# A change to a kernel

A Trainium2 kernel in raw Bass. Each change is traced through the code before it is run; then its result is given, and at the end why.

## The inputs

From the reference program:

~~~python
D_MODEL = 1024
BATCH = 1
SEQ = 512
DEPTH = 1
ATTN_HEADS = 8
ATTN_KV_HEADS = 2
HEAD_DIM = 64
ATTN_WIDTH = ATTN_HEADS * HEAD_DIM
WINDOW = 128
ATTN_BLOCK = 128
N_BUCKETS = 32
MAX_DISTANCE = 128
SSD_HEADS = 8
SSD_HEAD_DIM = 64
SSD_INNER = SSD_HEADS * SSD_HEAD_DIM
SSD_STATE = 128
SSD_GROUPS = 2
SSD_CONV = 4
SSD_CHUNK = 128
MIX_WIDTH = ATTN_WIDTH + SSD_INNER
PEER_HEADS = 8
N_KEYS = 128
N_EXPERTS = N_KEYS * N_KEYS
PEER_KEY_DIM = 256
PEER_HALF = PEER_KEY_DIM // 2
PEER_TOPK = 16
PEER_BLOCK = 128
EPS = 1e-6
KV_COLS = ATTN_KV_HEADS * HEAD_DIM
XBC_COLS = SSD_INNER + 2 * SSD_GROUPS * SSD_STATE
OFF_K = ATTN_WIDTH
OFF_V = OFF_K + KV_COLS
OFF_Z = OFF_V + KV_COLS
OFF_XBC = OFF_Z + SSD_INNER
OFF_DT = OFF_XBC + XBC_COLS
IN_COLS = OFF_DT + SSD_HEADS
kernel_name = 'hymba_swa_ssd_peer_block'
_drawn_inputs = setup_inputs
def setup_inputs(seed: int = 0) -> dict:
    key = jax.random.key(seed)
    ks = jax.random.split(key, 20)
    f32 = jnp.float32
    nrm = lambda k, shape, scale: (jax.random.normal(k, shape, f32) * scale)
    dt0 = jnp.exp(jax.random.uniform(ks[5], (DEPTH, SSD_HEADS), f32)
                  * (math.log(0.1) - math.log(0.001)) + math.log(0.001))
    return {
        'x': nrm(ks[0], (BATCH, SEQ, D_MODEL), 1.0),
        'norm_mix': 1.0 + nrm(ks[1], (DEPTH, D_MODEL), 0.05),
        'w_in': nrm(ks[2], (DEPTH, D_MODEL, IN_COLS), D_MODEL ** -0.5),
        'conv_w': nrm(ks[3], (DEPTH, SSD_CONV, XBC_COLS), SSD_CONV ** -0.5),
        'conv_b': nrm(ks[4], (DEPTH, XBC_COLS), 0.02),
        'dt_bias': dt0 + jnp.log(-jnp.expm1(-dt0)),
        'a_log': jnp.log(jax.random.uniform(ks[6], (DEPTH, SSD_HEADS), f32, 1.0, 16.0)),
        'd_skip': 1.0 + nrm(ks[7], (DEPTH, SSD_HEADS), 0.1),
        'ssd_norm_w': 1.0 + nrm(ks[8], (DEPTH, SSD_INNER), 0.05),
        'attn_sinks': nrm(ks[9], (DEPTH, ATTN_HEADS), 1.0),
        'w_out': nrm(ks[10], (DEPTH, MIX_WIDTH, D_MODEL), MIX_WIDTH ** -0.5),
        'rel_bias': nrm(ks[11], (N_BUCKETS, ATTN_HEADS), 0.5),
        'norm_ffn': 1.0 + nrm(ks[12], (DEPTH, D_MODEL), 0.05),
        'w_query': nrm(ks[13], (DEPTH, D_MODEL, PEER_HEADS * PEER_KEY_DIM), D_MODEL ** -0.5),
        'sub_keys1': nrm(ks[14], (DEPTH, N_KEYS, PEER_HALF), PEER_HALF ** -0.5),
        'sub_keys2': nrm(ks[15], (DEPTH, N_KEYS, PEER_HALF), PEER_HALF ** -0.5),
        'expert_down': nrm(ks[16], (DEPTH, N_EXPERTS, D_MODEL), D_MODEL ** -0.5),
        'expert_up': nrm(ks[17], (DEPTH, N_EXPERTS, D_MODEL), PEER_HEADS ** -0.5),
        'norm_final': 1.0 + nrm(ks[18], (D_MODEL,), 0.05),
    }
def setup_inputs(seed=0):
    import zlib
    import numpy as np
    out = dict(_drawn_inputs(seed))
    spreads = {}
    factors = {'attn_sinks': 3.907}
    for name, (base, spread) in spreads.items():
        noise = np.random.default_rng([zlib.crc32(name.encode()), seed]).standard_normal(out[name].shape)
        drawn = base * np.exp(spread * noise) if base else spread * noise
        out[name] = __import__('jax').numpy.asarray(drawn.astype(out[name].dtype))
    for name, factor in factors.items():
        out[name] = (out[name] * factor).astype(out[name].dtype)
    return out
~~~

## The kernel

This version passes the check below. Parts that the changes do not touch are left out, as marked.

~~~python
import math
from contextlib import ExitStack
import numpy as np
import concourse.bass as bass
from concourse import mybir
ALU = mybir.AluOpType
ACT = mybir.ActivationFunctionType
AX = mybir.AxisListType
F32 = mybir.dt.float32
I32 = mybir.dt.int32
U32 = mybir.dt.uint32
P = 128
D = 1024
KT = D // P
SEQ = 512
NT = SEQ // P
HEADS, KV_HEADS, HD = 8, 2, 64
WINDOW = 128
N_BUCKETS, MAX_DISTANCE = 32, 128
SH, SP, SN, SG = 8, 64, 128, 2
SR = SH // SG
CONV = 4
XBC = SH * SP + 2 * SG * SN
NXB = XBC // P
PH, NK, TOPK = 8, 128, 16
# ... lines 26 to 28 left out
NEG = -1e30
LOWEST = -3.0e38
LW = 3 * P
# ... lines 32 to 36 left out
def layer(nc, x, w_in_blocks, w_dt, norm_mix, conv_w, conv_b, dt_bias, a_log, d_skip, ssd_norm_w, sinks, w_out,
          rel_bias, bucket_line, norm_ffn, w_query, keys1_t, keys2_t, expert_down, expert_up, norm_final, out):
    line_dram = nc.dram_tensor("line_scratch", (P, HEADS * LW), F32, kind="Internal").ap()
    with ExitStack() as ctx:
        def sb(name, shape, dt=F32):
            return ctx.enter_context(nc.sbuf_tensor(name, shape, dt))
        SEMS = {}
        def sem(name):
            if name not in SEMS:
                SEMS[name] = ctx.enter_context(nc.semaphore(name))
            return SEMS[name]
        arena = sb("arena", [P, 24 * D])
        arena2 = sb("arena2", [P, 6 * D])
        wq = sb("wq", [P, KT, PH * 2 * P])
        h = sb("h", [P, NT, D])
        def slot(i, n=1, of=arena):
            return of[:, i * D:(i + n) * D]
# ... lines 54 to 60 left out
        v_sb = arena[:, 23 * D:23 * D + NT * P].rearrange("p (t c) -> p t c", t=NT)
        wo = slot(0, 8).rearrange("p (k c) -> p k c", k=KT)
        bias = slot(0, 2, arena2).rearrange("p (h k) -> p h k", h=HEADS)
# ... lines 64 to 70 stand in the diff
        xend = slot(10)[:, 0:512]
        bnat = slot(10)[:, 512:768]
        cbT = slot(10)[:, 768:1024]
        decay = slot(11).rearrange("p (g c) -> p g c", g=SG)
        mix = slot(12)
        mixT = slot(13).rearrange("p (k t) -> p k t", k=KT)
        y1 = arena[:, 23 * D + 512:24 * D]
# ... lines 78 to 80 left out
        xn2 = slot(16, 2).rearrange("p (b c) -> p b c", b=2)
        xn2T = slot(18).rearrange("p (k t) -> p k t", k=KT)
# ... lines 83 to 92 left out
        part = one[:, 704:736].rearrange("p (s k) -> p s k", s=2)
        pick = one[:, 736:752]
        score = slot(21, 2).rearrange("p (j n) -> p j n", j=2 * PH)
        hit = slot(23)[:, 0:512].rearrange("p (s k a) -> p s k a", s=2, k=TOPK)
# ... lines 97 to 102 stand in the diff
        gate = keep[:, 256:512].rearrange("p (b m) -> p b m", b=2)
# ... lines 104 to 110 stand in the diff
        wmix = sb("wmix", [P, KT])
        early = slot(2, 1, arena2)
        w_dt_sb = early[:, 0:64].rearrange("p (k c) -> p k c", k=KT)
        cw = early[:, 64:96].rearrange("p (w j) -> p w j", w=CONV)
        cb = early[:, 96:104]
        rb = sb("rb", [N_BUCKETS + 1, HEADS])
        hrow = sb("hrow", [P, 4, SH])
        ss = sb("ss", [P, 16])
        dtv = sb("dtv", [P, 8, NT * SH])
        sm = sb("sm", [P, 12, SH])
# ... lines 121 to 124 left out
        iota16 = keep[:, 856:872]
        iota16i = sb("iota16i", [P, TOPK], I32)
        inow = keep[:, 768:784].bitcast(I32).rearrange("p (b i) -> p b i", b=2)
        gnow, pre, gel = (keep[:, 784 + 16 * i:800 + 16 * i].rearrange("p (b i) -> p b i", b=2) for i in range(3))
        sq = sb("sq", [P, 8])
        actv = sb("actv", [P, 2, GROUP])
        ps = [ctx.enter_context(nc.psum_tensor(f"ps{i}", [P, 512], F32)) for i in range(8)]
        PT = (4, 7, 0, 1)
        block = ctx.enter_context(nc.Block())
        def link(eng, ins, name, count):
            count[name] = count.get(name, 0) + 1
            ins.then_inc(sem(name), 1)
            eng.wait_ge(sem(name), count[name])
        LOADS = {}
        def tile_steps(eng, t, iteration, middle=lambda t, n: None):
            with eng.Fori(0, 3) as r:
                iteration(t, r)
            middle(t + 1, 0)
            iteration(t, 3)
            middle(t + 1, 1)
            with eng.Fori(4, 6) as r:
                iteration(t, r)
            middle(t + 1, 2)
            iteration(t, 6)
            iteration(t, 7)
        @block.sync
        def _(sp):
            for t in range(NT):
                sp.dma_start(h[:, t, :], x[0, t * P:(t + 1) * P, :]).then_inc(sem(f"x_in{t}"), 16)
                if t == 0:
                    sp.dma_start(buckets, bucket_line).then_inc(sem("line_in"), 16)
                    sp.dma_start(rb[0:N_BUCKETS, :], rel_bias).then_inc(sem("line_in"), 16)
                    sp.dma_start(wmix[:], norm_mix).then_inc(sem("wmix_in"), 16)
            for b in range(NBLK):
                if b >= RING:
                    sp.wait_ge(sem("block_used"), b - RING + 1)
                sp.dma_start(ring[:, b % RING], w_in_blocks[b].rearrange("p (k c) -> p k c", k=KT)
                             ).then_inc(sem(f"ring{b % RING}"), 16)
                if b == 2:
                    sp.dma_start(cw, conv_w).then_inc(sem("conv_in"), 16)
                    sp.dma_start(cb, conv_b).then_inc(sem("conv_in"), 16)
                if b == 3:
                    sp.dma_start(w_dt_sb, w_dt.rearrange("p (k c) -> p k c", k=KT)).then_inc(sem("wdt_in"), 16)
# ... lines 168 to 183 stand in the diff
            sp.dma_start(w_fin, norm_final.to_broadcast([P, D])).then_inc(sem("wffn_in"), 16)
            for t in range(NT):
                sp.wait_ge(sem("final_ready"), t + 1)
                sp.dma_start(out[0, t * P:(t + 1) * P, :], xn2[:, t % 2, :]).then_inc(sem(f"stored{t}"), 16)
            for t in range(NT):
                sp.wait_ge(sem(f"stored{t}"), 16)
        @block.gpsimd
# ... lines 191 to 216 stand in the diff
                        gp.nop(nofuse=True)
# ... lines 218 to 229 stand in the diff
        @block.scalar
        def _(act):
            n = {}
            def copy(o, i, name="act_step", func=ACT.Copy, **kw):
                link(act, nc.scalar.activation(o, i, func, **kw), name, n)
# ... lines 235 to 242 stand in the diff
            for n_step, b in enumerate(STEPS):
                act.wait_ge(sem("step_ps"), n_step + 1)
                src = ps[n_step % 4]
                if b == DT:
# ... lines 247 to 254 stand in the diff
                    copy(v_sb, src[:].rearrange("p (t c) -> p t c", t=NT), "proj_out")
                else:
                    copy(zs[:, :, (b - B_Z) * P:(b - B_Z + 1) * P], src[:].rearrange("p (t c) -> p t c", t=NT),
                         "proj_out", ACT.Silu)
                if b == B_K + 3:
                    act.wait_ge(sem("conv_in"), 32)
                    for j in range(NXB):
                        act.wait_ge(sem("conv_done"), j + 1)
                        copy(xconv[:, j, :], xconv[:, j, :], "conv_act", ACT.Silu, bias=cb[:, j:j + 1])
                if b == B_V:
# ... lines 265 to 270 stand in the diff
                    act.wait_ge(sem("y_done"), c)
                copy(sm[:, 0, :], ps[7][:, 0:8], "acum_sb")
                copy(sm[:, 1, :], ps[7][:, 0:8], "decays", ACT.Exp)
                copy(sm[:, 2, :], ps[7][:, 8:16], "decays", ACT.Exp)
                act.wait_ge(sem("to_end"), c + 1)
# ... lines 276 to 286 stand in the diff
                k0 = 0 if c else P
                for hh in range(HEADS):
                    copy(prob[:, hh, k0:], prob[:, hh, k0:], "prob_exp", ACT.Exp, bias=sm[:, 6, hh:hh + 1],
                         accum_out=sm[:, 8, hh:hh + 1])
                copy(sm[:, 9, :], sm[:, 7, :], "prob_exp", ACT.Exp)
                for b in range(4):
                    if c:
                        act.wait_ge(sem("pt_ps"), c + 1)
                        copy(probT[:, b, :], ps[PT[b]][:], "pt_sb")
                    else:
# ... lines 297 to 302 stand in the diff
            def score_keys(t, part):
# ... lines 304 to 325 stand in the diff
            def experts(t, r):
                q = t * PH + r
                if not (t == NT - 1 and isinstance(r, int) and r == PH - 1):
                    exp_gates(q + 1)
                for half in range(2):
                    g = 2 * q + half
                    act.wait_ge(sem("dots"), 8 * g + 16)
                    nc.scalar.activation(gel[:, half], pre[:, half], ACT.Gelu).then_inc(sem("gelu"), 1)
                    act.wait_ge(sem("act_ready"), g + 1)
                    for i in range(GROUP):
# ... lines 336 to 344 stand in the diff
                final = xn2[:, t % 2, :]
                copy(final[:, 0:512], ps[4 + 2 * (t % 2)][:], "fin_sq", ACT.Square, accum_out=ss[:, 12:13])
                copy(final[:, 512:], ps[5 + 2 * (t % 2)][:], "fin_sq", ACT.Square, accum_out=ss[:, 13:14])
        @block.vector
        def _(dve):
            n = {}
            v = nc.vector
            def go(ins, name="dve_step"):
                link(dve, ins, name, n)
            def rms(o, i, width, name):
                cols = o.shape[1]
                m, t = sq[:, 0:cols], sq[:, 4:4 + cols]
                go(v.tensor_scalar(m, i, 1.0 / width, EPS, ALU.mult, ALU.add))
                go(v.tensor_scalar(t.bitcast(I32), m.bitcast(I32), 1, None, ALU.logical_shift_right))
                go(v.tensor_scalar(o.bitcast(I32), t.bitcast(I32), -1.0, float(0x5f3759df), ALU.mult, ALU.add))
                for step in range(3):
                    go(v.tensor_tensor(t, o, m, ALU.mult))
                    go(v.tensor_tensor(t, t, o, ALU.mult))
                    go(v.tensor_scalar(t, t, -0.5, 1.5, ALU.mult, ALU.add))
                    go(v.tensor_tensor(o, o, t, ALU.mult), name if step == 2 else "dve_step")
# ... lines 365 to 372 stand in the diff
                for b in range(2):
                    go(v.tensor_tensor(xnT[:, 4 * b:4 * b + 4, t * P:(t + 1) * P],
                                       ps[2 * (t % 2) + b][:].rearrange("p (k t) -> p k t", k=4),
                                       wmix[:, 4 * b:4 * b + 4].unsqueeze(2).to_broadcast([P, 4, P]), ALU.mult), "xT_sb")
            dve.wait_ge(sem("conv_in"), 32)
            dve.wait_ge(sem("const"), LOADS["const"])
            dve.wait_ge(sem("line_out"), 16)
# ... lines 380 to 386 left out
            dve.wait_ge(sem("proj_out"), NXB + 1)
# ... lines 388 to 403 left out
            go(v.scalar_tensor_tensor(acc, acc, 2.0, s, ALU.mult, ALU.mult))
            go(v.scalar_tensor_tensor(dt, u, 0.0, acc, ALU.max, ALU.add))
            go(v.tensor_tensor(as4(a), as4(dt), br(1), ALU.mult))
# ... lines 407 to 412 stand in the diff
                return z.unsqueeze(2).to_broadcast([P, SH, SP])
            def add_projection(c):
# ... lines 415 to 425 stand in the diff
                for g in range(SG):
                    dve.wait_ge(sem("seg_ps"), SG * c + g + 1)
                    go(v.tensor_tensor(decay[:, g].rearrange("p (r l) -> p r l", r=SR),
                                       ps[2 + g][:].rearrange("p (r l) -> p r l", r=SR),
                                       sm[:, 0, SR * g:SR * g + SR].unsqueeze(2).to_broadcast([P, SR, P]),
                                       ALU.subtract), "seg_sb")
# ... lines 432 to 439 stand in the diff
                if c:
                    go(v.tensor_tensor(heads(y2), heads(ps[5][:]), per_head(sm[:, 1, :]), ALU.mult))
                    go(v.tensor_tensor(y1, y1, y2, ALU.add))
                    go(v.tensor_tensor(heads(state[:]), heads(state[:]), per_head(sm[:, 2, :]), ALU.mult))
                    go(v.tensor_tensor(state[:], state[:], ps[6][:], ALU.add), "state_ready")
                else:
# ... lines 446 to 453 stand in the diff
                    src = ps[b][:].rearrange("p (h k) -> p h k", h=2)
                    go(v.scalar_tensor_tensor(prob[:, 2 * b:2 * b + 2, k0:], src[:, :, k0:], float(HD) ** -0.5,
                                              bias[:, 2 * b:2 * b + 2, k0:], ALU.mult, ALU.add), "score_sb")
                go(v.tensor_reduce(sm[:, 10, :], prob[:, :, k0:], AX.X, ALU.max))
# ... lines 458 to 463 stand in the diff
                go(v.tensor_tensor(sm[:, 11, :], sm[:, 8, :], sm[:, 9, :], ALU.add))
# ... lines 465 to 481 stand in the diff
                v.max_index(where[:, 0:8], vals[:, 0:8], values)
                v.drain()
                v.match_replace(values, vals[:, 0:8], values, LOWEST)
                v.drain()
                v.max(vals[:, 8:16], values)
                v.drain()
                v.max_index(where[:, 8:16], vals[:, 8:16], values)
            def search_halves(r):
                v.drain()
                v.tensor_copy(pair.rearrange("p s n -> p (s n)"),
                              score.rearrange("p j n -> p (j n)")[:, bass.ds(r * 2 * NK, 2 * NK)])
                v.drain()
                for s_ in range(2):
                    top16(pair[:, s_, :], pval[:, s_, :], pidx[:, s_, :])
                v.drain()
                v.tensor_copy(pidf, pidx)
            def search_sums(r, b):
                v.tensor_tensor(sums.rearrange("p (a b) -> p a b", a=TOPK),
                                pval[:, 0, :].unsqueeze(2).to_broadcast([P, TOPK, TOPK]),
                                pval[:, 1, :].unsqueeze(1).to_broadcast([P, TOPK, TOPK]), ALU.add)
                v.drain()
                top16(sums, tval, tpos)
                v.drain()
                v.tensor_scalar(digit[:, 0, :], tpos, 4, None, ALU.logical_shift_right)
                v.tensor_scalar(digit[:, 1, :], tpos, 15, None, ALU.bitwise_and)
                v.drain()
                v.tensor_copy(digf, digit)
                v.drain()
                v.tensor_tensor(hit, digf.unsqueeze(3).to_broadcast([P, 2, TOPK, TOPK]),
                                iota16.unsqueeze(1).unsqueeze(1).to_broadcast([P, 2, TOPK, TOPK]), ALU.is_equal)
                v.drain()
                v.tensor_tensor(hit, hit, pidf.unsqueeze(2).to_broadcast([P, 2, TOPK, TOPK]), ALU.mult)
                v.drain()
                v.tensor_reduce(part, hit, AX.X, ALU.add)
# ... lines 516 to 522 stand in the diff
                v.reciprocal(gsum[:, 1:2], gsum[:, 0:1])
# ... lines 524 to 530 stand in the diff
                settle = (r + 1, t % 2) if not (late and r + 1 >= PH) else (r + 1 - PH, (t + 1) % 2)
                find = (r + 2, t % 2) if not (late and r + 2 >= PH) else (r + 2 - PH, (t + 1) % 2)
# ... lines 533 to 535 left out
                if late and r == PH - 2 and t + 1 < NT:
                    dve.wait_ge(sem("s_sb"), 4 * (t + 2))
                for half in range(2):
                    g = 2 * q + half
                    for i in range(GROUP):
                        dve.wait_ge(sem(f"down{i}"), 16 * g + 16)
                        v.tensor_tensor_reduce(down[:, i, :], down[:, i, :], xn2[:, t % 2, :], 1.0, 0.0,
                                               ALU.mult, ALU.add, pre[:, half, i:i + 1]).then_inc(sem("dots"), 1)
                    dve.wait_ge(sem("gelu"), g + 1)
                    dve.wait_ge(sem("gnow_ready"), g + 1)
                    v.tensor_tensor(actv[:, half], gel[:, half], gnow[:, half], ALU.mult
                                    ).then_inc(sem("act_ready"), 1)
                    if half == 0:
# ... lines 549 to 554 stand in the diff
            def finish(t):
                final = xn2[:, t % 2, :]
                acc = ps[4 + 2 * (t % 2)], ps[5 + 2 * (t % 2)]
                dve.wait_ge(sem("fin_sq"), 2 * t + 2)
                go(v.tensor_tensor(ss[:, 14:15], ss[:, 12:13], ss[:, 13:14], ALU.add))
                rms(ss[:, 15:16], ss[:, 14:15], D, "dve_step")
# ... lines 561 to 577 stand in the diff
            mm = nc.tensor.matmul
            pe.wait_ge(sem("const"), LOADS["const"])
            for t in range(NT):
# ... lines 581 to 583 left out
                for k in range(KT):
                    last = nc.tensor.transpose(ps[2 * (t % 2) + k // 4][:, (k % 4) * P:(k % 4 + 1) * P],
                                               xn[:, t % 2, k * P:(k + 1) * P], ident[:])
                last.then_inc(sem("xT_ps"), 1)
            pe.wait_ge(sem("xT_sb"), 2 * NT)
            for n_step, b in enumerate(STEPS):
                bank = ps[n_step % 4]
                if n_step >= 4:
                    pe.wait_ge(sem("proj_out"), n_step - 3)
                if b == DT:
                    pe.wait_ge(sem("wdt_in"), 16)
                    for t in range(NT):
                        for k in range(KT):
                            last = mm(bank[:, t * SH:(t + 1) * SH], xnT[:, k, t * P:(t + 1) * P], w_dt_sb[:, k, :],
                                      start=(k == 0), stop=(k == KT - 1))
                    last.then_inc(sem("step_ps"), 1)
# ... lines 600 to 602 left out
                if b < B_V:
                    for k in range(KT):
                        last = mm(bank[:], w[:, k, :], xnT[:, k, :], start=(k == 0), stop=(k == KT - 1))
                else:
                    for t in range(NT):
                        for k in range(KT):
                            last = mm(bank[:, t * P:(t + 1) * P], xnT[:, k, t * P:(t + 1) * P], w[:, k, :],
                                      start=(k == 0), stop=(k == KT - 1))
# ... lines 611 to 624 stand in the diff
            a = dtv[:, 7, :]
            def out_projection(c):
                pe.wait_ge(sem("mixT_sb"), 2 * c + 2)
                pe.wait_ge(sem("wo_in"), 16)
                for b in range(2):
                    for k in range(KT):
# ... lines 631 to 636 stand in the diff
                mm(ps[7][:, 0:8], tri[:], ac, start=True, stop=True)
                mm(ps[7][:, 8:16], ones[:], ac, start=True, stop=True).then_inc(sem("acum_ps"), 1)
# ... lines 639 to 642 left out
                for g in range(SG):
                    last = mm(ps[1][:, (2 + g) * P:(3 + g) * P], xconv[:, 4 + g, tc], xconv[:, 6 + g, tc],
                              start=True, stop=True)
                last.then_inc(sem("nat_ps"), 1)
                if c:
# ... lines 648 to 659 stand in the diff
                if c:
                    pe.wait_ge(sem("state_ready"), c)
# ... lines 662 to 668 left out
                pe.wait_ge(sem("lm_ready"), SG * (c + 1))
                for hh in range(SH):
                    last = mm(ps[4][:, hh * SP:(hh + 1) * SP], decay[:, hh // SR, (hh % SR) * P:(hh % SR + 1) * P],
                              xdt[:, hh * SP:(hh + 1) * SP], start=True, stop=True)
                last.then_inc(sem("y_ps"), 1)
                k0 = 0 if c else P
                for hh in range(HEADS):
                    half = slice(HD * (hh // 4), HD * (hh // 4) + HD)
                    last = mm(ps[hh // 2][:, (hh % 2) * 256 + k0:(hh % 2) * 256 + 256],
                              qkT[half, 1 + hh % 4, tc], qkT[half, 0, c * P - P + k0:(c + 1) * P], start=True, stop=True)
                last.then_inc(sem("score_ps"), 1)
                if c:
# ... lines 681 to 687 stand in the diff
                                                   prob[:, hh, kb * P:(kb + 1) * P], ident[:])
                last.then_inc(sem("pt_ps"), 1)
                pe.wait_ge(sem("pt_sb"), 4 * c + 4)
                for hh in range(HEADS):
                    for kb in range(0 if c else 1, 2):
                        i = (hh % 2) * 2 + kb
                        last = mm(ps[2][:, hh * HD:(hh + 1) * HD], probT[:, hh // 2, i * P:(i + 1) * P],
# ... lines 695 to 736 stand in the diff
                    g = t * (SLOTS // GROUP) + 2 * r + half
                    for i in range(GROUP):
                        pe.wait_ge(sem("diag"), 8 * g + i + 1)
                        pe.wait_ge(sem(f"up{i}"), 16 * g + 16)
# ... lines 741 to 748 stand in the diff
                elif t == 0:
                    pe.wait_ge(sem("h_mixed"), NT)
                for b in range(2):
                    mm(ps[4 + 2 * (t % 2) + b][:], ident[:], h[:, t, b * 512:(b + 1) * 512], start=True, stop=False,
                       skip_group_check=True)
# ... lines 754 to 808 left out
~~~

## The check

Each version is built for the chip and then run in the instruction-level simulator with its race detector on. The run must end, and the outputs must be finite and agree with the reference within bounds. A version can fail by a data race, a semaphore race, a deadlock, NaN or inf, wrong values, a read of memory that it has not written, or a refusal by the build. The simulator fills memory that was never written with NaN and refuses most reads of bytes that still belong to an earlier tile. The race detector takes semaphore waits and drains, with what follows from them, as order. Queue order serves between TensorE's matmuls and transposes, except in the row-tile case below; on another engine it does not order a compute instruction's write after an earlier compute instruction's read, whatever the distance. It also counts as data races, when nothing orders them, two engines on one PSUM bank and 32-partition quadrant, reads included; two matmuls from different row tiles of one tiling mode into one bank and quadrant; and two Pool instructions in which different Q7 cores both read or both write the same 16 partitions, the cores being counted from each operand's start partition. A wait on an engine's compute instruction covers its earlier compute instructions. Most reads of SBUF or PSUM bytes last written under another tensor's name are refused, padding included.

## Change 1, to the kernel above

~~~diff
--- before.py
+++ after.py
@@ -64,7 +64,7 @@
         prob = slot(2, 2, arena2).rearrange("p (h k) -> p h k", h=HEADS)
         probT = slot(4, 2, arena2).rearrange("p (b c) -> p b c", b=4)
         xn = slot(4, 2, arena2).rearrange("p (b c) -> p b c", b=2)
-        line = arena[:, 14 * D:14 * D + HEADS * LW].rearrange("p (h m) -> p h m", h=HEADS)
+        line = arena[0:HEADS, 14 * D:14 * D + LW]
         buckets = arena[0:N_BUCKETS + 1, 18 * D:18 * D + LW]
         xs = slot(9)[:, 0:512]
         xdt = slot(9)[:, 512:1024]
@@ -97,6 +97,7 @@
         qT = slot(0, 2, arena2).rearrange("p (j t) -> p j t", j=2 * PH)
         diag = slot(2, 1, arena2).rearrange("p (s c) -> p s c", s=GROUP)
         w_ffn = slot(3, 1, arena2)
+        early_w = slot(8)
         w_fin = slot(4, 1, arena2)
         keep = slot(5, 1, arena2)
         idx = keep[:, 0:256].bitcast(I32).rearrange("p (b m) -> p b m", b=2)
@@ -104,7 +105,6 @@
         keysT = keep[:, 512:768].rearrange("p (s n) -> p s n", s=2)
         ident = sb("ident", [P, P])
         tri = sb("tri", [P, P])
-        negm = sb("negm", [P, P])
         ones = sb("ones", [P, P])
         state = sb("state", [P, 512])
         wn = sb("wn", [P, 512])
@@ -168,16 +168,18 @@
                     for i, row in enumerate((dt_bias, a_log, d_skip, sinks)):
                         sp.dma_start(hrow[:, i, :], row.to_broadcast([P, SH])).then_inc(sem("rows_in"), 16)
                     sp.dma_start(wn[:], ssd_norm_w.to_broadcast([P, 512])).then_inc(sem("rows_in"), 16)
-                if b == 9:
-                    sp.wait_ge(sem("line_done"), HEADS)
-                    sp.dma_start(line_dram, line).then_inc(sem("line_out"), 16)
+                if b == 5:
+                    sp.wait_ge(sem("line_done"), 1)
+                    rows = bass.AP(line_dram.tensor, 0, [[LW, HEADS], [HEADS * LW, P], [1, LW]])
+                    sp.dma_start(rows, line.unsqueeze(1).to_broadcast([HEADS, P, LW])).then_inc(sem("line_out"), 16)
                     sp.wait_ge(sem("line_out"), 16)
                     skew = bass.AP(line_dram.tensor, P - 1, [[HEADS * LW - 1, P], [LW, HEADS], [1, 2 * P]])
                     sp.dma_start(bias, skew).then_inc(sem("bias_in"), 16)
             sp.wait_ge(sem("block_used"), NBLK)
             sp.dma_start(wo, w_out.rearrange("(k p) c -> p k c", p=P)).then_inc(sem("wo_in"), 16)
             sp.dma_start(wq[:], w_query.rearrange("(k p) c -> p k c", p=P)).then_inc(sem("wq_in"), 16)
-            sp.wait_ge(sem("h_mixed"), NT)
+            sp.dma_start(early_w, norm_ffn.to_broadcast([P, D])).then_inc(sem("early_w_in"), 16)
+            sp.wait_ge(sem("pv_ps"), NT)
             sp.dma_start(keysT[:, 0, :], keys1_t).then_inc(sem("wq_in"), 16)
             sp.dma_start(keysT[:, 1, :], keys2_t).then_inc(sem("wq_in"), 16)
             sp.dma_start(w_ffn, norm_ffn.to_broadcast([P, D])).then_inc(sem("wffn_in"), 16)
@@ -191,26 +193,22 @@
         def _(gp):
             n = {}
             link(gp, gp.memset(ones[:], 1.0), "const", n)
-            link(gp, gp.memset(negm[:], 0.0), "const", n)
             link(gp, gp.affine_select(out=ident[:], in_=ones[:], compare_op=ALU.is_equal, fill=0.0, base=0,
                                       pattern=[[-1, P]], channel_multiplier=1), "const", n)
             link(gp, gp.affine_select(out=tri[:], in_=ones[:], compare_op=ALU.is_ge, fill=0.0, base=0,
-                                      pattern=[[1, P]], channel_multiplier=-1), "const", n)
-            link(gp, gp.affine_select(out=negm[:], in_=negm[:], compare_op=ALU.is_ge, fill=NEG, base=0,
                                       pattern=[[1, P]], channel_multiplier=-1), "const", n)
             link(gp, gp.iota(iota16i[:], pattern=[[1, TOPK]], base=0, channel_multiplier=0), "const", n)
             for j in range(NXB):
                 link(gp, gp.memset(xraw[:, j, 0:PAD], 0.0), "const", n)
             LOADS["const"] = n["const"]
             def gather(t, r):
-                gp.wait_ge(sem("head_routed"), t * PH + r + 1)
+                gp.wait_ge(sem("routed"), t * PH + r + 1)
                 for half in range(2):
                     g = t * (SLOTS // GROUP) + 2 * r + half
                     part = bass.ds((2 * r + half) * GROUP, GROUP)
                     if half == 0:
                         gp.wait_ge(sem("up_free"), 8 * g + 1)
                     gp.tensor_copy(inow[:, half], idx[:, t % 2, part]).then_inc(sem("inow_ready"), 1)
-                    gp.tensor_copy(gnow[:, half], gate[:, t % 2, part]).then_inc(sem("gnow_ready"), 1)
                     gp.wait_ge(sem("inow_ready"), g + 1)
                     for i in range(GROUP):
                         gp.wait_ge(sem("dots"), 8 * g + i + 1)
@@ -218,12 +216,16 @@
                         gp.indirect_dma_start(down[:, i, :], None, expert_down,
                                               bass.IndirectOffsetOnAxis(ap=inow[:, half, i:i + 1], axis=0)
                                               ).then_inc(sem(f"down{i}"), 16)
+                    if half == 0:
+                        gp.wait_ge(sem("gated"), t * PH + r + 1)
+                    gp.tensor_copy(gnow[:, half], gate[:, t % 2, part]).then_inc(sem("gnow_ready"), 1)
                     for i in range(GROUP):
                         gp.wait_ge(sem("up_free"), 8 * g + i + 1)
                         gp.nop(nofuse=True)
                         gp.indirect_dma_start(up[:, i, :], None, expert_up,
                                               bass.IndirectOffsetOnAxis(ap=inow[:, half, i:i + 1], axis=0)
                                               ).then_inc(sem(f"up{i}"), 16)
+            gp.wait_ge(sem("wo_ps"), NT)
             for t in range(NT):
                 with gp.Fori(0, PH) as r:
                     gather(t, r)
@@ -235,8 +237,8 @@
             for t in range(NT):
                 act.wait_ge(sem(f"x_in{t}"), 16)
                 copy(slot(19), h[:, t, :], "sq_x", ACT.Square, accum_out=ss[:, t:t + 1])
-            act.wait_ge(sem("x_rms"), 1)
-            for t in range(NT):
+            for t in range(NT):
+                act.wait_ge(sem("x_rms"), t // 2 + 1)
                 if t >= 2:
                     act.wait_ge(sem("xT_ps"), t - 1)
                 copy(xn[:, t % 2, :], h[:, t, :], "xn_ready", scale=ss[:, 8 + t:9 + t])
@@ -247,8 +249,9 @@
                     copy(dtv[:, 0, :], src[:, 0:NT * SH], "proj_out")
                 elif b < NXB:
                     copy(xraw[:, b, PAD:], src[:], "proj_out")
-                    act.wait_ge(sem("line_ps"), b + 1)
-                    copy(line[:, b, :], ps[4 + b % 2][:, 0:LW], "line_done")
+                    if b == 0:
+                        act.wait_ge(sem("line_ps"), 1)
+                        copy(line, ps[4][0:HEADS, 0:LW], "line_done")
                 elif b < B_V:
                     copy(qkT[:, b - B_K, :], src[:], "proj_out")
                 elif b == B_V:
@@ -265,6 +268,16 @@
                     act.wait_ge(sem("dt_abs"), 1)
                     copy(dtv[:, 2, :], dtv[:, 1, :], "dt_exp", ACT.Exp, scale=-1.0)
                     copy(hrow[:, 1, :], hrow[:, 1, :], "dt_exp", ACT.Exp)
+            def transposed(t):
+                act.wait_ge(sem("xn2T_ps"), t + 1)
+                for b in range(2):
+                    copy(xn2T[:, 4 * b:4 * b + 4, :], ps[b][:].rearrange("p (k t) -> p k t", k=4), "xn2T_sb")
+            def queries(t, b):
+                act.wait_ge(sem("q_ps"), 4 * t + b + 1)
+                copy(qT[:, 4 * b:4 * b + 4, :], ps[2 + b % 2][:].rearrange("p (j t) -> p j t", j=4), "q_sb")
+            def scores(t, b):
+                act.wait_ge(sem("s_ps"), 4 * t + b + 1)
+                copy(score[:, 4 * b:4 * b + 4, :], ps[b % 2][:].rearrange("p (j t) -> p j t", j=4), "s_sb")
             for c in range(NT):
                 act.wait_ge(sem("acum_ps"), c + 1)
                 if c:
@@ -276,11 +289,15 @@
                 copy(sm[:, 3, :], sm[:, 4, :], "decays", ACT.Exp)
                 act.wait_ge(sem("nat_ps"), c + 1)
                 copy(xs, ps[0][:], "nat_sb")
+                act.wait_ge(sem("cb_ready"), c + 1)
                 copy(bnat, ps[1][:, 0:256], "nat_sb")
-                copy(cbT, ps[1][:, 256:512], "nat_sb")
                 for g in range(SG):
                     act.wait_ge(sem("seg_sb"), SG * c + g + 1)
                     copy(decay[:, g], decay[:, g], "seg_exp", ACT.Exp)
+                if c == NT - 1:
+                    act.wait_ge(sem("y_ps"), NT)
+                    act.wait_ge(sem("h_mixed"), 1)
+                    copy(xn2[:, 1, :], h[:, 0, :], "sq_h", ACT.Square, accum_out=ss[:, 4:5])
                 act.wait_ge(sem("neg_max"), c + 1)
                 if c:
                     act.wait_ge(sem("pt_ps"), c)
@@ -297,6 +314,8 @@
                         act.wait_ge(sem("pt_ps"), c + 1)
                         half = ps[PT[b]][:].rearrange("p (i q) -> p i q", i=4)[:, 1::2, :]
                         copy(probT[:, b, :].rearrange("p (i q) -> p i q", i=4)[:, 1::2, :], half, "pt_sb")
+                if c == NT - 1:
+                    transposed(0)
                 act.wait_ge(sem("mixT_ps"), c + 1)
                 for b in range(2):
                     copy(mixT[:, 4 * b:4 * b + 4, :], ps[3 + b][:].rearrange("p (k t) -> p k t", k=4), "mixT_sb")
@@ -304,22 +323,15 @@
                 if t == NT:
                     return
                 if part == 0:
-                    if t == 0:
-                        act.wait_ge(sem("h_mixed"), NT)
                     copy(wide, h[:, t, :], "sq_h", ACT.Square, accum_out=ss[:, 4 + t:5 + t])
-                    act.wait_ge(sem("xn2T_ps"), t + 1)
-                    for b in range(2):
-                        copy(xn2T[:, 4 * b:4 * b + 4, :], ps[b][:].rearrange("p (k t) -> p k t", k=4), "xn2T_sb")
+                    transposed(t)
                 if part < 2:
                     for b in range(2 * part, 2 * part + 2):
-                        act.wait_ge(sem("q_ps"), 4 * t + b + 1)
-                        copy(qT[:, 4 * b:4 * b + 4, :], ps[2 + b % 2][:].rearrange("p (j t) -> p j t", j=4), "q_sb")
+                        queries(t, b)
                 else:
-                    if t:
-                        act.wait_ge(sem("found"), t * PH)
+                    act.wait_ge(sem("found"), t * PH)
                     for b in range(4):
-                        act.wait_ge(sem("s_ps"), 4 * t + b + 1)
-                        copy(score[:, 4 * b:4 * b + 4, :], ps[b % 2][:].rearrange("p (j t) -> p j t", j=4), "s_sb")
+                        scores(t, b)
             def exp_gates(q):
                 act.wait_ge(sem("found"), q + 1)
                 nc.scalar.activation(eg, tdiff, ACT.Exp, accum_out=gsum[:, 0:1]).then_inc(sem("gate_exp"), 1)
@@ -336,9 +348,11 @@
                         act.wait_ge(sem("up_free"), 8 * g + i + 1)
                         nc.scalar.activation(diag[:, i, :], ident[:], ACT.Copy, scale=actv[:, half, i:i + 1]
                                              ).then_inc(sem("diag"), 1)
-            for part in range(3):
-                score_keys(0, part)
-            exp_gates(0)
+            for b in range(4):
+                queries(0, b)
+                scores(0, b)
+                if b == 1:
+                    exp_gates(0)
             for t in range(NT):
                 tile_steps(act, t, experts, score_keys)
                 act.wait_ge(sem("peer_done"), t + 1)
@@ -365,8 +379,9 @@
             v.memset(actv[:, 0], 0.0).then_inc(sem("dots"), 8)
             v.memset(actv[:, 1], 0.0).then_inc(sem("up_free"), 8)
             go(v.memset(rb[N_BUCKETS:N_BUCKETS + 1, :], 1.0), "rb_ones")
-            dve.wait_ge(sem("sq_x"), NT)
-            rms(ss[:, 8:12], ss[:, 0:4], D, "x_rms")
+            for half in (0, 2):
+                dve.wait_ge(sem("sq_x"), half + 2)
+                rms(ss[:, 8 + half:10 + half], ss[:, half:half + 2], D, "x_rms")
             for t in range(NT):
                 dve.wait_ge(sem("xT_ps"), t + 1)
                 dve.wait_ge(sem("wmix_in"), 16)
@@ -407,6 +422,7 @@
             go(v.tensor_scalar(a, a, -1.0, None, ALU.mult), "a_ready")
             dve.wait_ge(sem("conv_act"), NXB)
             dve.wait_ge(sem("bias_in"), 16)
+            dve.wait_ge(sem("early_w_in"), 16)
             def heads(z):
                 return z.rearrange("p (h c) -> p h c", h=SH)
             def per_head(z):
@@ -415,11 +431,22 @@
                 dve.wait_ge(sem("wo_ps"), c + 1)
                 go(v.tensor_tensor(h[:, c, 0:512], h[:, c, 0:512], ps[5][:], ALU.add))
                 go(v.tensor_tensor(h[:, c, 512:], h[:, c, 512:], ps[6][:], ALU.add), "h_mixed")
+            def norm_ffn_tile(t, weights):
+                dve.wait_ge(sem("sq_h"), t + 1)
+                rms(ss[:, 8 + t:9 + t], ss[:, 4 + t:5 + t], D, "dve_step")
+                if t >= 2:
+                    dve.wait_ge(sem(f"stored{t - 2}"), 16)
+                go(v.scalar_tensor_tensor(xn2[:, t % 2, :], h[:, t, :], ss[:, 8 + t:9 + t], weights, ALU.mult, ALU.mult),
+                   "xn2_ready")
             for c in range(NT):
                 dtc = dt[:, c * SH:(c + 1) * SH]
                 dve.wait_ge(sem("decays"), 3 * c + 2)
                 go(v.tensor_tensor(sm[:, 4, :], ps[7][:, 8:16], sm[:, 0, :], ALU.subtract), "to_end")
-                dve.wait_ge(sem("nat_sb"), 3 * c + 3)
+                dve.wait_ge(sem("nat_ps"), c + 1)
+                go(v.tensor_tensor(cbT.rearrange("p (g l) -> p g l", g=SG),
+                                   ps[1][:, 256:512].rearrange("p (g l) -> p g l", g=SG),
+                                   tri[:].unsqueeze(1).to_broadcast([P, SG, P]), ALU.mult), "cb_ready")
+                dve.wait_ge(sem("nat_sb"), 2 * c + 2)
                 dve.wait_ge(sem("decays"), 3 * c + 3)
                 go(v.tensor_tensor(heads(xdt), heads(xs), per_head(dtc), ALU.mult), "xdt")
                 go(v.tensor_tensor(heads(xend), heads(xdt), per_head(sm[:, 3, :]), ALU.mult), "xend")
@@ -432,8 +459,8 @@
                 for g in range(SG):
                     dve.wait_ge(sem("seg_exp"), SG * c + g + 1)
                     dg = decay[:, g].rearrange("p (r l) -> p r l", r=SR)
-                    go(v.tensor_tensor(dg, dg, cbT[:, g * P:(g + 1) * P].unsqueeze(1).to_broadcast([P, SR, P]),
-                                       ALU.mult), "lm_ready")
+                    go(v.scalar_tensor_tensor(dg, dg, 1.0, cbT[:, g * P:(g + 1) * P].unsqueeze(1)
+                                              .to_broadcast([P, SR, P]), ALU.min, ALU.mult), "lm_ready")
                 dve.wait_ge(sem("y_ps"), c + 1)
                 go(v.tensor_tensor(heads(y1), heads(xs), per_head(hrow[:, 2, :]), ALU.mult))
                 go(v.tensor_tensor(y1, y1, ps[4][:], ALU.add))
@@ -446,8 +473,6 @@
                     go(v.tensor_copy(state[:], ps[6][:]), "state_ready")
                 go(v.tensor_tensor(y1, y1, zs[:, c, :], ALU.mult))
                 go(v.tensor_tensor_reduce(y2, y1, y1, 1.0, 0.0, ALU.mult, ALU.add, sm[:, 5, 0:1]))
-                rms(sm[:, 5, 1:2], sm[:, 5, 0:1], 512, "dve_step")
-                go(v.scalar_tensor_tensor(mix[:, 512:], y1, sm[:, 5, 1:2], wn[:], ALU.mult, ALU.mult), "y_done")
                 k0 = 0 if c else P
                 dve.wait_ge(sem("score_ps"), c + 1)
                 for b in range(4):
@@ -458,6 +483,10 @@
                 go(v.tensor_tensor(sm[:, 10, :], sm[:, 10, :], hrow[:, 3, :], ALU.max))
                 go(v.tensor_tensor(sm[:, 7, :], hrow[:, 3, :], sm[:, 10, :], ALU.subtract))
                 go(v.tensor_scalar(sm[:, 6, :], sm[:, 10, :], -1.0, None, ALU.mult), "neg_max")
+                rms(sm[:, 5, 1:2], sm[:, 5, 0:1], 512, "dve_step")
+                go(v.scalar_tensor_tensor(mix[:, 512:], y1, sm[:, 5, 1:2], wn[:], ALU.mult, ALU.mult), "y_done")
+                if c == NT - 1:
+                    norm_ffn_tile(0, early_w)
                 if c:
                     add_projection(c - 1)
                 dve.wait_ge(sem("prob_exp"), 9 * c + 9)
@@ -465,17 +494,6 @@
                 go(v.reciprocal(sm[:, 11, :], sm[:, 11, :]))
                 dve.wait_ge(sem("pv_ps"), c + 1)
                 go(v.tensor_tensor(heads(mix[:, 0:512]), heads(ps[2][:]), per_head(sm[:, 11, :]), ALU.mult), "mix_ready")
-            add_projection(NT - 1)
-            def norm_ffn_tile(t):
-                dve.wait_ge(sem("wffn_in"), 32)
-                dve.wait_ge(sem("sq_h"), t + 1)
-                rms(ss[:, 8 + t:9 + t], ss[:, 4 + t:5 + t], D, "dve_step")
-                if t >= 2:
-                    dve.wait_ge(sem(f"stored{t - 2}"), 16)
-                go(v.scalar_tensor_tensor(xn2[:, t % 2, :], h[:, t, :], ss[:, 8 + t:9 + t], w_ffn, ALU.mult, ALU.mult),
-                   "xn2_ready")
-                if t == 0:
-                    go(v.tensor_copy(iota16, iota16i[:]))
             def top16(values, vals, where):
                 v.max(vals[:, 0:8], values)
                 v.drain()
@@ -516,7 +534,7 @@
                 v.drain()
                 v.scalar_tensor_tensor(pick, part[:, 0, :], float(NK), part[:, 1, :], ALU.mult, ALU.add)
                 v.drain()
-                v.tensor_copy(idx[:, b, bass.ds(r * TOPK, TOPK)], pick)
+                v.tensor_copy(idx[:, b, bass.ds(r * TOPK, TOPK)], pick).then_inc(sem("routed"), 1)
                 v.tensor_scalar(tdiff, tval, tval[:, 0:1], None, ALU.subtract).then_inc(sem("found"), 1)
             def settle_gates(q, r, b):
                 dve.wait_ge(sem("gate_exp"), q + 1)
@@ -524,7 +542,7 @@
                 v.drain()
                 v.tensor_scalar(pick, eg, gsum[:, 1:2], None, ALU.mult)
                 v.drain()
-                v.tensor_copy(gate[:, b, bass.ds(r * TOPK, TOPK)], pick).then_inc(sem("head_routed"), 1)
+                v.tensor_copy(gate[:, b, bass.ds(r * TOPK, TOPK)], pick).then_inc(sem("gated"), 1)
             def experts(t, r):
                 q = t * PH + r
                 late = isinstance(r, int)
@@ -549,6 +567,8 @@
                         if settle:
                             settle_gates(q + 1, *settle)
                         if find:
+                            if t == 0:
+                                dve.wait_ge(sem("s_sb"), 4)
                             search_halves(find[0])
                     elif find:
                         search_sums(*find)
@@ -561,17 +581,21 @@
                 go(v.scalar_tensor_tensor(final[:, 0:512], acc[0][:], ss[:, 15:16], w_fin[:, 0:512], ALU.mult, ALU.mult))
                 go(v.scalar_tensor_tensor(final[:, 512:], acc[1][:], ss[:, 15:16], w_fin[:, 512:], ALU.mult, ALU.mult),
                    "final_ready")
-            norm_ffn_tile(0)
-            dve.wait_ge(sem("s_sb"), 4)
-            for q in range(2):
-                search_halves(q)
-                v.drain()
-                if q:
-                    settle_gates(0, 0, 0)
-                    v.drain()
-                search_sums(q, 0)
-            for t in range(NT):
-                tile_steps(dve, t, experts, lambda t, part: norm_ffn_tile(t) if part == 0 and t < NT else None)
+            dve.wait_ge(sem("wffn_in"), 32)
+            dve.wait_ge(sem("s_sb"), 1)
+            go(v.tensor_copy(iota16, iota16i[:]))
+            search_halves(0)
+            v.drain()
+            search_sums(0, 0)
+            add_projection(NT - 1)
+            search_halves(1)
+            v.drain()
+            settle_gates(0, 0, 0)
+            v.drain()
+            search_sums(1, 0)
+            dve.wait_ge(sem("wffn_in"), 32)
+            for t in range(NT):
+                tile_steps(dve, t, experts, lambda t, part: norm_ffn_tile(t, w_ffn) if part == 0 and t < NT else None)
                 finish(t)
         @block.tensor
         def _(pe):
@@ -611,14 +635,10 @@
                 last.then_inc(sem("step_ps"), 1)
                 pe.wait_ge(sem("step_ps"), n_step + 1)
                 pe.nop(nofuse=True).then_inc(sem("block_used"), 1)
-                if b < NXB:
-                    if b == 0:
-                        pe.wait_ge(sem("line_in"), 32)
-                        pe.wait_ge(sem("rb_ones"), 1)
-                    if b >= 2:
-                        pe.wait_ge(sem("line_done"), b - 1)
-                    mm(ps[4 + b % 2][:, 0:LW], rb[:, b:b + 1].to_broadcast([N_BUCKETS + 1, P]), buckets,
-                       start=True, stop=True).then_inc(sem("line_ps"), 1)
+                if b == 0:
+                    pe.wait_ge(sem("line_in"), 32)
+                    pe.wait_ge(sem("rb_ones"), 1)
+                    mm(ps[4][0:HEADS, 0:LW], rb[:], buckets, start=True, stop=True).then_inc(sem("line_ps"), 1)
             pe.wait_ge(sem("proj_out"), len(STEPS))
             pe.wait_ge(sem("conv_act"), NXB)
             pe.wait_ge(sem("a_ready"), 1)
@@ -631,6 +651,29 @@
                         last = mm(ps[5 + b][:], mixT[:, k, :], wo[:, k, b * 512:(b + 1) * 512], start=(k == 0),
                                   stop=(k == KT - 1))
                 last.then_inc(sem("wo_ps"), 1)
+            def transpose_normed(t):
+                pe.wait_ge(sem("xn2_ready"), t + 1)
+                for k in range(KT):
+                    last = nc.tensor.transpose(ps[k // 4][:, (k % 4) * P:(k % 4 + 1) * P],
+                                               xn2[:, t % 2, k * P:(k + 1) * P], ident[:])
+                last.then_inc(sem("xn2T_ps"), 1)
+            def queries(t, b):
+                if b >= 2:
+                    pe.wait_ge(sem("q_sb"), 4 * t + b - 1)
+                for j in range(4):
+                    for k in range(KT):
+                        col = (4 * b + j) * P
+                        last = mm(ps[2 + b % 2][:, j * P:(j + 1) * P], wq[:, k, col:col + P], xn2T[:, k, :],
+                                  start=(k == 0), stop=(k == KT - 1))
+                last.then_inc(sem("q_ps"), 1)
+            def scores(t, b):
+                pe.wait_ge(sem("q_sb"), 4 * t + b + 1)
+                if b >= 2:
+                    pe.wait_ge(sem("s_sb"), 4 * t + b - 1)
+                for j in range(4):
+                    last = mm(ps[b % 2][:, j * P:(j + 1) * P], qT[:, 4 * b + j, :], keysT[:, j % 2, :],
+                              start=True, stop=True)
+                last.then_inc(sem("s_ps"), 1)
             for c in range(NT):
                 tc = slice(c * P, (c + 1) * P)
                 ac = a[:, c * SH:(c + 1) * SH]
@@ -648,12 +691,9 @@
                     pe.wait_ge(sem("mixT_sb"), 2 * c)
                 for g in range(SG):
                     bank = ps[2 + g][:].rearrange("p (r l) -> p r l", r=SR)
-                    mm(bank, ident[:], negm[:].unsqueeze(1).to_broadcast([P, SR, P]), start=True, stop=False,
-                       skip_group_check=True)
                     for r in range(SR):
                         hh = g * SR + r
-                        last = mm(bank[:, r, :], ac[:, hh:hh + 1].to_broadcast([P, P]), tri[:], start=False,
-                                  stop=(r == SR - 1), skip_group_check=True)
+                        last = mm(bank[:, r, :], ac[:, hh:hh + 1].to_broadcast([P, P]), tri[:], start=True, stop=True)
                     last.then_inc(sem("seg_ps"), 1)
                 if c >= 2:
                     pe.wait_ge(sem("h_mixed"), c - 1)
@@ -681,7 +721,6 @@
                     pe.wait_ge(sem("state_ready"), c + 1)
                     out_projection(c - 1)
                 pe.wait_ge(sem("prob_exp"), 9 * c + 9)
-                pe.wait_ge(sem("y_done"), c + 1)
                 for hh in range(HEADS):
                     for kb in range(0 if c else 1, 2):
                         last = nc.tensor.transpose(ps[PT[hh // 2]][:, ((hh % 2) * 2 + kb) * P:((hh % 2) * 2 + kb + 1) * P],
@@ -695,42 +734,25 @@
                                   v_sb[:, c - 1 + kb, (hh // 4) * HD:(hh // 4 + 1) * HD], start=(kb == 0 or c == 0),
                                   stop=(kb == 1))
                 last.then_inc(sem("pv_ps"), 1)
+                if c == NT - 1:
+                    transpose_normed(0)
                 pe.wait_ge(sem("mix_ready"), c + 1)
                 for k in range(KT):
                     last = nc.tensor.transpose(ps[3 + k // 4][:, (k % 4) * P:(k % 4 + 1) * P], mix[:, k * P:(k + 1) * P],
                                                ident[:])
                 last.then_inc(sem("mixT_ps"), 1)
-            out_projection(NT - 1)
             def score_keys(t, part):
                 if t == NT:
                     return
                 if part == 0:
-                    pe.wait_ge(sem("xn2_ready"), t + 1)
-                    for k in range(KT):
-                        last = nc.tensor.transpose(ps[k // 4][:, (k % 4) * P:(k % 4 + 1) * P],
-                                                   xn2[:, t % 2, k * P:(k + 1) * P], ident[:])
-                    last.then_inc(sem("xn2T_ps"), 1)
+                    transpose_normed(t)
                     pe.wait_ge(sem("xn2T_sb"), 2 * t + 2)
-                    pe.wait_ge(sem("wq_in"), 48)
                 if part < 2:
                     for b in range(2 * part, 2 * part + 2):
-                        if b >= 2:
-                            pe.wait_ge(sem("q_sb"), 4 * t + b - 1)
-                        for j in range(4):
-                            for k in range(KT):
-                                col = (4 * b + j) * P
-                                last = mm(ps[2 + b % 2][:, j * P:(j + 1) * P], wq[:, k, col:col + P], xn2T[:, k, :],
-                                          start=(k == 0), stop=(k == KT - 1))
-                        last.then_inc(sem("q_ps"), 1)
+                        queries(t, b)
                 else:
                     for b in range(4):
-                        pe.wait_ge(sem("q_sb"), 4 * t + b + 1)
-                        if b >= 2:
-                            pe.wait_ge(sem("s_sb"), 4 * t + b - 1)
-                        for j in range(4):
-                            last = mm(ps[b % 2][:, j * P:(j + 1) * P], qT[:, 4 * b + j, :], keysT[:, j % 2, :],
-                                      start=True, stop=True)
-                        last.then_inc(sem("s_ps"), 1)
+                        scores(t, b)
             def experts(t, r):
                 acc = ps[4 + 2 * (t % 2)], ps[5 + 2 * (t % 2)]
                 for half in range(2):
@@ -741,8 +763,14 @@
                         mm(acc[0][:], diag[:, i, :], up[:, i, 0:512], start=False, stop=False, skip_group_check=True)
                         mm(acc[1][:], diag[:, i, :], up[:, i, 512:], start=False, stop=False,
                            skip_group_check=True).then_inc(sem("up_free"), 1)
-            for part in range(3):
-                score_keys(0, part)
+            pe.wait_ge(sem("xn2T_sb"), 2)
+            pe.wait_ge(sem("wq_in"), 48)
+            queries(0, 0)
+            scores(0, 0)
+            out_projection(NT - 1)
+            for b in range(1, 4):
+                queries(0, b)
+                scores(0, b)
             for t in range(NT):
                 if t >= 2:
                     pe.wait_ge(sem("final_ready"), t - 1)
~~~

### Trace

1. The diff, hunk by hunk.
- `line` shrinks to 8 partitions × 384. `early_w = slot(8)` is new. `negm` goes.
- SP writes the line at b == 5 through a replicating DMA. It loads `early_w`, and the key/w_ffn/w_fin loads now wait on `pv_ps` instead of `h_mixed`.
- Pool drops the negm builders, splits `head_routed` into `routed` and `gated`, moves the `gnow` copy and adds a `wo_ps` wait.
- ACT splits the `x_rms` wait, copies one line, lets DVE produce `cbT`, squares tile 0 early, and gains helpers `transposed`, `queries`, `scores`.
- DVE splits rms in halves, masks `cbT` by `tri`, clamps decay by `min`, moves `y_done` after `neg_max`, normalises tile 0 in chunk 3, and starts the search after `s_sb` 1.
- PE runs one line matmul, unmasked segment sums, no `y_done` wait, and early transposes, queries and scores.

2. Line. `mm(ps[4][0:HEADS, 0:LW], rb[:], buckets)` has stationary [33, 8] and moving [33, 384], so the output is [8, 384], 1536 bytes in one bank. It waits `line_in` 32 and `rb_ones`. ACT copies after `line_ps` 1 and SP waits `line_done` 1. The DRAM pattern `[[LW, 8], [3072, 128], [1, 384]]` puts head h of row p at 3072p + 384h. The source steps partitions only in dim 0, then repeats with step 0, which the Trainium skill allows for a source. The skew reads 127 − p + m within a head row, at most 382. SP waits `line_out` 16 before it. SP at b == 5 needs only block 0 consumed; blocks 0 to 5 are already issued by then. The order inside `STEPS` is left out.

3. x_rms. The first half runs at `sq_x` 2 and writes ss 8:10, the second at 4. ACT waits 1, 1, 2, 2 for t = 0..3. The counts match, and ACT's accumulators 2 and 3 are other bytes than 0:2.

4. Can removing the mask matter? Segment values for l < s are now positive and `ACT.Exp` may reach inf, since a can be near −16·dt over 128 steps. Then `scalar_tensor_tensor(dg, dg, 1.0, cbT..., ALU.min, ALU.mult)` gives min(inf, 1) = 1, times a `cbT` that is zero where tri is zero, so 0. For l ≥ s the exponent is at most about 0, so the clamp changes nothing beyond rounding. `tri` keeps free − partition ≥ 0, which is l ≥ s with s on partitions, as in `cbT` from B as stationary. No inf times zero occurs. A finiteness test on intermediates would see inf; the check as stated names the outputs, so this remains a modest risk.

5. Segment bank. Four matmuls with `start=True` fill disjoint 128-column parts of ps2 or ps3. Each is a complete group; `first_mm` clears bits and not data, per the Trainium skill's PSUM page, so the earlier parts survive.

6. ps1 is now read by two engines. DVE reads columns 256:512 after `nat_ps`. ACT copies `xs` from ps0 meanwhile, then waits `cb_ready` c+1 before ps1. Bank 1 is thus never shared. DVE then waits `nat_sb` 2c+2: ACT makes two per chunk, so 2 at c = 0 and 8 at c = 3. The masking op has one PSUM input and one SBUF input, which is legal. PE lines 639–642 and 662–668 are left out, so any count on `nat_sb` there cannot be seen.

7. Removed PE wait on `y_done` before transposes into ps4, ps7, ps0, ps1. Who read them? DVE adds ps4 into y1 and reads scores from ps0..3, all before `neg_max`. ACT waits `neg_max` before the exps, and PE waits `prob_exp` 9c+9. The chain covers these reads. ps5 and ps6 for `out_projection(c-1)` are covered by `state_ready` c+1. `mix[:, 512:]` reaches PE through `mix_ready`, later in DVE's order than `y_done`.

8. Chunk 3 cycle check. ACT squares h tile 0 after `y_ps` 4 and `h_mixed` 1 (made at c = 1). DVE emits `neg_max`, `y_done`, then waits `sq_h` 1, writes xn2 0, and then waits `wo_ps` 3, which PE issued before its `prob_exp` wait. PE transposes prob, ACT copies `pt_sb` to 16, PE makes pv, then waits `xn2_ready` 1. ACT's `transposed(0)` waits `xn2T_ps` 1 and PE goes on to `mix_ready` 4. Every wait points backwards, so there is no cycle. ps0 and ps1 were released by `pt_sb` 16.

9. Slots 16 to 18 in chunk 3. `xn2[:, 1]` is written after `y_ps` 4, which covers PE's earlier reads of xconv. What zs and qkT occupy is left out (lines 54–60), and both are read after `y_ps`. `line` of the old version, 14 to 16, together with DVE's `line_out` wait before the conv fits xconv in that range; the printed lines show no zs there. xn2T is written only after `xn2T_ps` 1, when PE's score reads and DVE's zs read are past.

10. `early_w` in slot 8. Its DMA follows `block_used` NBLK, as does `wo`. The chunk buffers start at slot 9 (`xs`), so none of them collides. Whether the ring or `xraw` held slot 8 is left out; the ring would be released by that same wait. DVE waits `early_w_in` 16 before reading. Anything Pool gathers over it follows `wo_ps` 4, itself after `mix_ready` 4 and so after `norm_ffn_tile(0, early_w)`.

11. arena2 slots 3, 4, 5 are reloaded at `pv_ps` 4. prob was last read by PE transposes and probT by the pv matmuls, both before it. DVE's last prob read precedes `neg_max`. DVE writes `iota16` after `wffn_in` 32, so after `pv_ps` too. PE waits `wq_in` 48, the full count of its three DMAs.

12. Prologue banks. `queries(0,0)` writes ps2 after `mix_ready` 4, when DVE has read it. `scores(0,0)` writes ps0 after `xn2T_sb` 2. `out_projection(3)` waits `mixT_sb` 8, which also frees ps3 for `queries(0,1)`. Query b = 2 waits `q_sb` 1 and b = 3 waits 2; scores b = 2, 3 wait `s_sb` 1, 2. ACT's order q0, s0, q1, s1, exp_gates(0), q2, ... matches PE's order. `exp_gates(0)` needs `found` 1, which DVE gives after `s_sb` 1, before `add_projection(3)`.

13. Is the search data there? Score block 0 holds j = 0..3, heads 0 and 1, which are exactly `search_halves(0)` and `(1)`. Head 2 is searched in `experts(0, 0)`, behind `s_sb` 4. `hit` overlies `v_sb`, whose last read precedes `pv_ps`. `tdiff` is rewritten by `search_sums(1,0)` only after `settle_gates(0)` waited `gate_exp` 1.

14. Next tile. PE's transposes for t = 1 wait `xn2_ready` 2, which DVE gives after experts r = 0..2 and hence after `s_sb` 4, so ps0 and ps1 are free. ACT squares h tile 1 after `found` counts that follow `add_projection(3)`. The accumulator in ps4 and ps5 starts after `h_mixed` 4.

15. Pool. `routed` and `gated` each rise once per head. gather(0) starts its downs from `routed` 1 and `dots` 8 (memset). `gnow` waits `gated` 1, already produced in the prologue. gather(1) waits `gated` 2, from half 0 of head 0, which needs no `gnow_ready` count beyond 1. Overwriting `gnow[:, half]` at g follows the up waits of g − 1, which show g − 2 finished; that includes DVE's read for `actv`. Middle head q behaves alike: `gated` q+2 comes in half 0 of q. The last head is settled in head 6.

16. Weighing. No fault follows from the printed lines. The riskiest new access is `xn2[:, 1, :]` and `xn2T` written while chunk 3 is open; `act.wait_ge(sem("y_ps"), NT)` and the `xn2T_ps` chain close it as far as the layout shows. What remains is the unseen occupant of slot 8, the unseen `nat_sb` users and the passing inf in the decay. The forecast is a pass.

Verdict before the run: it passes the check (chance of passing: 77 in 100).

### Result

The version produced NaN or inf.

~~~text
NonfiniteError: dt.float32@arena_set+11264:[[24576, 128], [1, 512]]_acted has 2508 nonfinite elements, 3.826904296875%
~~~

## Trying a fix

Step 4 found it. Offset 11264 is 11 × 1024, slot 11, and 512 columns are `decay[:, 0]`; `_acted` marks the ScalarE output. The 2508 nonfinite elements are its passing infinities. The clamp must precede `ACT.Exp`, since `ALU.min` afterwards comes too late.

~~~diff
--- before.py
+++ after.py
@@ -456,5 +456,6 @@
                                        ps[2 + g][:].rearrange("p (r l) -> p r l", r=SR),
                                        sm[:, 0, SR * g:SR * g + SR].unsqueeze(2).to_broadcast([P, SR, P]),
-                                       ALU.subtract), "seg_sb")
+                                       ALU.subtract))
+                    go(v.tensor_scalar(decay[:, g], decay[:, g], 0.0, None, ALU.min), "seg_sb")
                 for g in range(SG):
                     dve.wait_ge(sem("seg_exp"), SG * c + g + 1)
~~~

The exponent is now at most 0 for both groups, so `ACT.Exp` gives at most 1, and the `tri` mask in `cbT` still removes the entries with l < s. The subtraction is waited for through `dve_step` before the in-place clamp, and `seg_sb` still rises once per group, so its counts hold. The remaining risk is a fault that the stop hid: slot 8's occupant, left-out `nat_sb` waits, or the early prologue. Chance of passing: 84 in 100.

The patched version passed the check.

The run confirms that clamping the exponent before `ACT.Exp` cures the fault; the patched version was not run on a chip. The mask's removal and `tri` in `cbT` stay. The patch costs one more in-place VectorE instruction per group, ordered by `dve_step`. It leaves the later `ALU.min` with 1.0 nearly idle: `Exp` of at most 0 is at most 1, so a plain `ALU.mult` would serve there.

## Why change 1 failed

The rule, that an activation's own nonfinite result stops the run, comes from the message. In the passing kernel `negm`, filled with `NEG = -1e30` where l < s, went into the bank first, so `Exp` made those elements 0.

By the code's arithmetic, min(inf, 1) × 0 = 0, so the failing version's outputs should be unharmed on a chip (likely, not run).

The trace in hindsight. Step 4 went wrong. It derived the overflow correctly, "`ACT.Exp` may reach inf", and then closed it with "the check as stated names the outputs, so this remains a modest risk". It took the wording on outputs as a reason to rate an intermediate inf a modest risk; the run shows that an activation's own result is tested too. It also left the size at "may".

The printed inputs give it: `a_log` is the log of a uniform draw from 1 to 16. The raw dt projection has a spread near 1, since `w_in` is scaled by `D_MODEL ** -0.5`. At the top of the ranges of `dt_bias` and `a_log`, a mean softplus near 0.1 times 16 over up to 127 steps is about 200, well over the 88.7 at which fp32 `Exp` overflows. Overflow in the far corner of a fast-decaying head was therefore a real prospect.

Step 4's statement that min and the zeroed `cbT` remove the inf is sound, but it concerns the instruction after the failing one. Step 16 wrongly said "No fault follows from the printed lines" and listed "the passing inf in the decay" last, behind layout doubts, although it was the one fault shown by arithmetic. Those doubts did not come true: the patched version passed with the layout and the `nat_sb` counts unchanged.

To carry over. When an additive mask before an exponential is replaced by a multiplication or clamp after it, compute the largest unmasked exponent from the input ranges. If it passes about 88.7 in fp32, this check stops at the exponential's own output, whatever later instructions do with the inf.
